# A change to a kernel

A Trainium2 kernel in Tile for eight cores. Each change is traced through the code before it is run; then its result is given, and at the end why.

## The inputs

From the reference program:

~~~python
D_MODEL = 1024
BATCH = 1
SEQ = 1024
DEPTH = 1
A_WIDTH = 256
A_GROUPS = 4
A_GDIM = A_WIDTH // A_GROUPS
CHUNK = 128
B_WIDTH = 256
POOL_WINDOWS = (2, 4, 8, 16)
B_GROUPS = len(POOL_WINDOWS)
B_GDIM = B_WIDTH // B_GROUPS
C_HEADS = 4
C_HEAD_DIM = 64
C_VDIM = 2 * C_HEAD_DIM
C_QK_WIDTH = C_HEADS * 2 * C_HEAD_DIM
C_V_WIDTH = C_HEADS * C_VDIM
Q_BLOCK = 128
N_BUCKETS = 32
MAX_EXACT = 16
MAX_DISTANCE = 128
IN_COLS = 2 * A_WIDTH + B_WIDTH + 2 * C_QK_WIDTH + C_V_WIDTH
N_BRANCH = 3
D_FF = 2816
CONV_WIDTH = 3
EPS = 1e-6
kernel_name = 'hybrid_gated_parallel_block'
_drawn_inputs = setup_float32
def setup_float32(seed: int = 0) -> dict:
    key = jax.random.key(0)
    ks = jax.random.split(key, 24)
    L, D = DEPTH, D_MODEL
    def nrm(k, shape, scale):
        return jax.random.normal(k, shape, jnp.float32) * scale
    def gain(k, shape):
        return 1.0 + nrm(k, shape, 0.05)
    return {
        'x': nrm(ks[0], (BATCH, SEQ, D), 1.0),
        'attn_norm_g': gain(ks[1], (L, D)),
        'w_in': nrm(ks[2], (L, D, IN_COLS), D ** -0.5),
        'w_gate': nrm(ks[3], (L, D, N_BRANCH * D), D ** -0.5),
        'b_gate': nrm(ks[4], (L, N_BRANCH * D), 0.01),
        'sgu_ln_g': gain(ks[5], (L, A_WIDTH)),
        'sgu_ln_b': nrm(ks[6], (L, A_WIDTH), 0.01),
        'sgu_w': nrm(ks[7], (L, A_GROUPS, CHUNK, CHUNK), CHUNK ** -0.5),
        'sgu_b': gain(ks[8], (L, A_GROUPS, CHUNK)),
        'proj_a': nrm(ks[9], (L, A_WIDTH, D), A_WIDTH ** -0.5),
        'pool_w': nrm(ks[10], (L, B_GROUPS, B_GDIM, B_GDIM), B_GDIM ** -0.5),
        'pool_scale': gain(ks[11], (L, B_WIDTH)),
        'proj_b': nrm(ks[12], (L, B_WIDTH, D), B_WIDTH ** -0.5),
        'diff_lam': nrm(ks[13], (L, 4, C_HEAD_DIM), 0.1),
        'diff_subln_g': gain(ks[14], (L, C_VDIM)),
        'proj_c': nrm(ks[15], (L, C_V_WIDTH, D), C_V_WIDTH ** -0.5),
        'w_out': nrm(ks[16], (L, D, D), D ** -0.5),
        'ffn_norm_g': gain(ks[17], (L, D)),
        'w_up': nrm(ks[18], (L, D, 2 * D_FF), D ** -0.5),
        'conv_w': nrm(ks[19], (L, CONV_WIDTH, D_FF), CONV_WIDTH ** -0.5),
        'conv_b': nrm(ks[20], (L, D_FF), 0.01),
        'w_down': nrm(ks[21], (L, D_FF, D), D_FF ** -0.5),
        'rel_bias': nrm(ks[22], (N_BUCKETS, C_HEADS), 0.5),
        'final_norm_g': gain(ks[23], (D,)),
    }
def setup_float32(seed=0):
    import zlib
    import numpy as np
    out = dict(_drawn_inputs(seed))
    spreads = {}
    factors = {'b_gate': 8.0,
     'sgu_ln_g': 4.987,
     'sgu_ln_b': 59.285,
     'sgu_b': 3.891,
     'pool_scale': 2.778,
     'diff_lam': 8.0,
     'diff_subln_g': 2.968,
     'conv_b': 24.651,
     'ffn_norm_g': 3.481}
    for name, (base, spread) in spreads.items():
        noise = np.random.default_rng([zlib.crc32(name.encode()), seed]).standard_normal(out[name].shape)
        drawn = base * np.exp(spread * noise) if base else spread * noise
        out[name] = jnp.asarray(drawn.astype(out[name].dtype))
    for name, factor in factors.items():
        out[name] = (out[name] * factor).astype(out[name].dtype)
    return out
def setup_inputs():
    return {k: jnp.asarray(v).astype(jnp.bfloat16) for k, v in setup_float32(0).items()}
~~~

## The kernel

This version passes the check below. Parts that the changes do not touch are left out, as marked.

~~~python
import math
import ml_dtypes
import numpy as np
import concourse.bass as bass
from concourse import mybir
from concourse.kernels.custom_comms.operand import DstId, remote_transfer
from concourse.libnrt import PhysicalAddress, logical_to_physical_core_id
from concourse.replica_groups import get_dma_mask_from_physical
BF = mybir.dt.bfloat16
F32 = mybir.dt.float32
ACT = mybir.ActivationFunctionType
ALU = mybir.AluOpType
AX = mybir.AxisListType
GROUP = [list(range(8))]
NBF = ml_dtypes.bfloat16
NEG = -1e30
def input_shard_spec():
    return {
        "x": (None, ("core_a", "core_b", "hbm"), None),
        "rel_bias": (None, ("core_a", "core_b")),
        "w_down": (None, "hbm", None),
        "conv_w": (None, None, "hbm"),
        "conv_b": (None, "hbm"),
    }
def _bucket(r):
    n = max(r, 0)
    if n < 16:
        return n
    v = 16 + int(np.float32(np.log(np.float32(n) / np.float32(16))) / np.float32(math.log(8.0)) * np.float32(16))
    return min(v, 31)
def _consts():
    cb = np.zeros((128, 448), np.float32)
# ... lines 33 to 36 left out
    for r in range(128):
        cb[r, 384 + r % 64] = 1.0
    oh = np.zeros((2, 33, 512), np.float32)
    for j in range(2):
        for side in range(2):
            for b in range(2):
                delta = 0 if side == 0 else 64 * (2 * j - 1)
                for n in range(127):
                    r = 128 * (1 - b) + delta + 63 - n
                    col = (side * 2 + b) * 128 + n
                    if r < 0:
                        oh[j, 32, col] = 1.0
                    else:
                        oh[j, _bucket(r), col] += 1.0
                        oh[j, 31, col] -= 1.0
    pc = np.zeros((8, 128, 40), np.float32)
    wins = (2, 4, 8, 16)
    for c in range(8):
        for p in range(128):
            for blk in range(2):
                w = wins[2 * blk + p // 64]
                for t in range(16):
                    pc[c, p, blk * 16 + t] = w / min(t + 1, w) if c == 0 else 1.0
                pc[c, p, 37 + blk] = 1.0 / w
            pc[c, p, 32] = 0.0 if c == 0 else 1.0
            odd = c % 2 == 1
            pc[c, p, 33] = 1.0 if odd else 0.0
            pc[c, p, 34] = 1.0 if (not odd and c > 0) else 0.0
            pc[c, p, 35] = 1.0 if (odd and c > 1) else 0.0
            pc[c, p, 36] = 0.0 if odd else 1.0
            pc[c, p, 39] = 0.125
    return cb.astype(NBF), oh.astype(NBF), pc
def _peer(arm, r):
    return logical_to_physical_core_id(arm.logical - arm.logical % 8 + r, arm.node_id_4)
def _mask(arm, a, b):
    return get_dma_mask_from_physical(_peer(arm, a), _peer(arm, b))
def _bits(m):
    return bin(m).count("1")
def kernel(tc, ins, outs):
    nc = tc.nc
    out = outs[0]
    V, S, G, T = nc.vector, nc.scalar, nc.gpsimd, nc.tensor
# ... lines 79 to 82 left out
    pid = nc.partition_id()
    def send(cc, arm, r, dst_rank, src, dst):
        me = arm.logical % 8
        pa = PhysicalAddress.from_phys(_peer(arm, dst_rank))
        m = _mask(arm, me, dst_rank)
        return remote_transfer(dst_ids=[DstId(rid=pa.rid, pnc=pa.pnc)], dma_engine_mask=m, remote_sem=r.sem, src=src, dst=dst)
    def a2a(dst, src):
        with tc.collective(replica_groups=GROUP, shared_outs=[dst[:]], sems=1, alternate_barrier_sems=True) as cc:
            (r,) = cc.sems
            inc = cc.remote_dma_broadcast_einops(dst[:], src[:], remote_sem=r, rearrange="R p S f -> S p R f")
            cc.wait_inc(r, inc, acquire=[dst[:]])
    def pair(dst, src):
        with tc.collective(replica_groups=GROUP, shared_outs=[dst[:]], sems=1, alternate_barrier_sems=True) as cc:
            (r,) = cc.sems
            for arm in tc.SwitchCoreId([mybir.EngineType.Pool], n=128):
                me = arm.logical % 8
                cc.remote_dma_fused([send(cc, arm, r, me ^ 1, src[:], dst[:])])
                n = _bits(_mask(arm, me, me ^ 1))
            cc.wait_inc(r, n, acquire=[dst[:]])
    loads = []
    def after(i, *deps):
        for d in deps:
            tc.add_manual_dep(
                i.ins,
                d.ins.name,
                mybir.DependencyInfo(mybir.DependencyClass.Sync, mybir.DependencyReason.DATA),
                reason="load pacing",
            )
    def order(i, dep):
        tc.add_manual_dep(
            i.ins,
            dep.ins.name,
            mybir.DependencyInfo(mybir.DependencyClass.NoSync, mybir.DependencyReason.SCHED_ONLY),
            reason="queue order",
        )
    last_small = [None]
    def chained(dst, src, dep=None):
        i = nc.sync.dma_start(dst, src)
        if dep is not None:
            after(i, dep)
        if last_small[0] is not None:
            order(i, last_small[0])
        last_small[0] = i
    def load(dst, src, gate=2, dep=None):
        i = nc.sync.dma_start(dst, src)
        if dep is not None:
            after(i, dep)
        if len(loads) >= gate:
            after(i, loads[-gate])
        loads.append(i)
        return i
    with (
        tc.sbuf_pool(name="wt", bufs=1) as wt,
        tc.sbuf_pool(name="sb", bufs=1) as sb,
        tc.sbuf_pool(name="sb2", bufs=2) as sb2,
        tc.tile_pool(name="dr", bufs=1, space=bass.MemoryType.DRAM) as dr,
    ):
        x_sb = sb.tile([128, 1024], BF, name="x_sb")
        cb = sb.tile([128, 448], BF, name="cb")
        prA = sb.tile([8, 128], BF, name="prA")
        prB = sb.tile([72, 128], BF, name="prB")
        pc = sb.tile([128, 40], F32, name="pc")
        nc.sync.dma_start(x_sb[:], ins["x"][0])
        nc.sync.dma_start(cb[:], cb_d[:])
        nc.sync.dma_start(prA[:], ins["attn_norm_g"].rearrange("o (k p) -> (o k) p", p=128))
        ident = cb[:, 0:128]
        jmat = cb[0:64, 128:256]
        tri = cb[:, 256:384]
        e2 = cb[:, 384:448]
        mhalf = sb.tile([128, 8], F32, name="mhalf")
        warm = sb.tile([128, 1], F32, name="warm")
        ones = sb.tile([1, 128], BF, name="ones")
        V.memset(mhalf[:], -0.5)
        V.memset(warm[:], 1.0)
        V.memset(ones[:], 1.0)
        dummy = sb.tile([128, 512], BF, name="dummy")
        V.memset(dummy[:], 1.0)
        G.tensor_tensor(warm[:], warm[:], mhalf[:, 0:1], op=ALU.pow)
        warm2 = sb.tile([128, 1], F32, name="warm2")
        S.activation(warm2[:], mhalf[:, 0:1], ACT.Gelu)
        wab = [wt.tile([128, 4, 768], BF, name=f"wab{i}") for i in range(2)]
        w_in = ins["w_in"][0].rearrange("(k p) n -> p k n", p=128)
        for i in range(2):
            nc.sync.dma_start(wab[i][:], w_in[:, 4 * i : 4 * i + 4, 0:768])
        wqkv = wt.tile([128, 3, 8, 128], BF, name="wqkv")
        head = pid // 2
        def load_qkv(i, **kw):
            load(wqkv[:, i, :, :], w_in[:, :, bass.ds(head * 128 + (768 + 512 * i), 128)], **kw)
        sguw = sb.tile([128, 4, 128], BF, name="sguw")
        lng = sb.tile([128, 256], BF, name="lng")
        lnb = sb.tile([128, 256], BF, name="lnb")
        bs = sb.tile([1, 512], BF, name="bs")
        nc.gpsimd.dma_start(bs[:], ins["sgu_b"].rearrange("o g t -> o (g t)"))
        relb = sb.tile([33, 1], BF, name="relb")
        V.memset(relb[:], NEG)
        nc.gpsimd.dma_start(relb[0:32, :], ins["rel_bias"][:, :])
        oh = sb.tile([33, 512], BF, name="oh")
        nc.sync.dma_start(oh[:], oh_d[bass.ds(pid % 2, 1), :, :].rearrange("o p f -> (o p) f"))
        load_qkv(1)
        dl = sb.tile([128, 256], BF, name="dl")
        nc.gpsimd.dma_start(dl[:], ins["diff_lam"].rearrange("o a d -> o (a d)").partition_broadcast(128))
        pwd = sb.tile([128, 2, 128], BF, name="pwd")
        V.memset(pwd[:], 0.0)
        pwv = ins["pool_w"][0].rearrange("(b g) c d -> g c b d", g=2)
        bgv = ins["b_gate"].rearrange("o (k p) -> (o k) p", p=128)
        rvd = dr.tile([1, 512], BF, name="rvd")
        rvs = sb.tile([1, 512], BF, name="rvs")
        hank = sb.tile([64, 4, 64], BF, name="hank")
        rvap = rvd[:]
        def load_mid(dep):
            load_qkv(0, dep=dep)
            load_qkv(2)
            order(loads[-1], loads[-2])
            last_small[0] = loads[-1]
            chained(hank[:], bass.AP(tensor=rvap.tensor, offset=rvap.offset, ap=[[1, 64], [128, 4], [1, 64]]))
        def load_small(dep):
            wgv = ins["w_gate"][0].rearrange("(k p) n -> p k n", p=128)
            load(wg[0][:], wgv[:, :, bass.ds(head * 256, 256)], dep=dep)
            order(loads[-1], last_small[0])
            last_small[0] = loads[-1]
            chained(sguw[:], ins["sgu_w"][0].rearrange("g t s -> t g s"))
            chained(lng[:], ins["sgu_ln_g"][0:1, :].partition_broadcast(128))
            chained(lnb[:], ins["sgu_ln_b"][0:1, :].partition_broadcast(128))
            for g in range(2):
                q = 64 * g
                chained(pwd[q : q + 64, :, q : q + 64], pwv[g])
            chained(pc[:], pc_d[bass.ds(pid, 1), :, :].rearrange("o p f -> (o p) f"))
        wg = [wt.tile([128, 8, 256], BF, name=f"wg{i}") for i in range(3)]
        pall = wt.tile([128, 8, 1024], BF, name="pall")
        pa, pb, pcw = pall[:, 0:2, :], pall[:, 2:4, :], pall[:, 4:8, :]
        wo = [wt.tile([128, 2, 1024], BF, name=f"wo{i}") for i in range(4)]
        fg = sb.tile([128, 1024], BF, name="fg")
# ... lines 215 to 220 left out
        def load_up(gi, half, dep=None):
            f0, nf = fgroups[gi]
            tag = {2: ("wg0", "wg1"), 3: ("wo0", "wo1"), 4: ("wab0", "wab1")}.get(gi, (f"wup{gi}_0", f"wup{gi}_1"))[half]
            w = wt.tile([128, 8, 128 * nf], BF, name=f"wup{gi}_{half}", tag=tag)
            load(w[:], wupv[:, :, bass.ds(par * 1408 + (2816 * half + 128 * f0), 128 * nf)], dep=dep)
            wup[gi][half] = w
        def load_down(gi, dep=None):
            f0, nf = fgroups[gi]
            wd = wt.tile([128, nf, 1024], BF, name=f"wdn{gi}", tag="wo2" if gi == 3 else f"wdn{gi}")
            load(wd[:], wdv[:, f0 : f0 + nf, :], dep=dep)
            wdn[gi] = wd
        def load_rest(dep, dep1):
            wgv = ins["w_gate"][0].rearrange("(k p) n -> p k n", p=128)
            for i in range(1, 3):
                load(wg[i][:], wgv[:, :, bass.ds(head * 256 + 1024 * i, 256)], dep=(None, dep1, None)[i])
                if i == 1:
                    order(loads[-1], last_small[0])
            load(pa, ins["proj_a"][0].rearrange("(k p) n -> p k n", p=128))
            load(pb, ins["proj_b"][0].rearrange("(k p) n -> p k n", p=128))
            pcv = ins["proj_c"][0].rearrange("(k p) n -> p k n", p=128)
            for i in range(2):
                load(pcw[:, 2 * i : 2 * i + 2, :], pcv[:, 2 * i : 2 * i + 2, :])
            wov = ins["w_out"][0].rearrange("(k p) n -> p k n", p=128)
            for i in range(4):
                load(wo[i][:], wov[:, 2 * i : 2 * i + 2, :])
            load_up(0, 0)
            load_up(0, 1)
            load_down(0)
            load_up(1, 0)
        def rms(x_ap, rows, name, n_out, eps=1e-6):
            junk = sb.tile([128, 1024], BF, name="junk", tag="junk")
            ss = sb.tile([rows, 1], F32, name=f"ss_{name}")
            rr = sb.tile([rows, 1], F32, name=f"rr_{name}")
            S.activation(junk[0:rows, :], x_ap, ACT.Square, scale=1.0 / 32.0, accum_out=ss[:])
            G.tensor_scalar(ss[:], ss[:], eps, None, op0=ALU.add)
            G.tensor_tensor(rr[:], ss[:], mhalf[0:rows, 0:1], op=ALU.pow)
            return rr
        with (
            tc.sbuf_pool(name="ea", bufs=1) as ea,
# ... lines 260 to 262 left out
        ):
            def mt(shape, dt=F32):
                return psM.tile(shape, dt, name="m", tag="m")
            def gt(shape, dt=F32):
                return psGt.tile(shape, dt, name="g", tag="g")
            dps = gt([128, 512])
            for i in range(7):
                T.matmul(dps[:], lhsT=dummy[:, 0:128], rhs=dummy[:], start=True, stop=True)
            gps = mt([128, 8], BF)
            T.transpose(gps[:], prA[:], cb[0:8, 0:8])
            ag = sb.tile([128, 8], F32, name="ag")
            V.tensor_copy(ag[:], gps[:])
            dg1 = sb.tile([128, 128], BF, name="dg1")
            ssx = sb.tile([128, 2], F32, name="ssx")
            rr = sb.tile([128, 1], F32, name="rr")
            junk = sb.tile([128, 1024], BF, name="junk", tag="junk")
# ... lines 279 to 282 left out
            hT = sb.tile([128, 8, 128], BF, name="hT")
            hsends = [ea.tile([128, 8, 256], BF, name=f"hsend{i}") for i in range(2)]
            halls = [ea.tile([128, 8, 256], BF, name=f"hall{i}") for i in range(2)]
            V.tensor_scalar(dg1[:], ident, rr[:, 0:1], None, op0=ALU.mult)
            def transposed(dst, src, dg, gain):
                for k0, nk, alloc in ((0, 4, mt), (4, 1, mt), (5, 3, gt)):
                    tp = alloc([128, nk, 128])
                    for k in range(nk):
                        lt = T.matmul(tp[:, k, :], lhsT=src[:, 128 * (k0 + k) : 128 * (k0 + k) + 128], rhs=dg[:], start=True, stop=True)
                    if k0 < 5:
                        ks = slice(k0, k0 + nk)
                        V.tensor_tensor(dst[:, ks, :], tp[:], gain[:, ks].unsqueeze(2).broadcast_to([128, nk, 128]), op=ALU.mult)
                    else:
                        for k in range(nk):
                            S.activation(dst[:, k0 + k, :], tp[:, k, :], ACT.Copy, scale=gain[:, k0 + k : k0 + k + 1])
                return lt
            ltr = transposed(hT, x_sb, dg1, ag)
            for i in range(6):
                dm = T.matmul(dps[:], lhsT=dummy[:, 0:128], rhs=dummy[:], start=True, stop=True)
                if i == 0:
                    after(dm, ltr)
            for hf in range(2):
                ks4 = slice(4 * hf, 4 * hf + 4)
                hsv = hsends[hf][:].rearrange("p s (k t) -> p s k t", k=4)
                for s in range(8):
                    j = s % 2
                    if s < 6:
                        cp = V.tensor_copy(hsv[:, s], hT[:, ks4, 64 * j : 64 * j + 64])
                    else:
                        cpa = S.activation(hsv[:, s], hT[:, ks4, 64 * j : 64 * j + 64], ACT.Copy)
            for br in range(3):
                order(S.dma_start(prB[8 + 2 * br : 10 + 2 * br, :], ins["b_gate"].rearrange("o (k p) -> (o k) p", p=128)[bass.ds(head * 2 + 8 * br, 2), :]), cpa)
            order(G.dma_start(prB[14:16, :], ins["pool_scale"].rearrange("o (k p) -> (o k) p", p=128)), rpow)
            order(G.dma_start(prB[0:8, :], ins["ffn_norm_g"].rearrange("o (k p) -> (o k) p", p=128)), rpow)
            order(G.dma_start(prB[16:17, :], ins["diff_subln_g"][:, :]), rpow)
            order(G.dma_start(prB[17:50, :], ins["conv_w"].rearrange("o w (f p) -> (o w f) p", p=128)), rpow)
            order(G.dma_start(prB[50:61, :], ins["conv_b"].rearrange("o (f p) -> (o f) p", p=128)), rpow)
            with tc.collective(replica_groups=GROUP, shared_outs=[halls[0][:], halls[1][:]], sems=2, alternate_barrier_sems=True) as cc:
                incs = [cc.remote_dma_broadcast_einops(halls[i][:], hsends[i][:], remote_sem=cc.sems[i], rearrange="R p S f -> S p R f") for i in range(2)]
                for i in range(2):
                    cc.wait_inc(cc.sems[i], incs[i], acquire=[halls[i][:]])
            def hav(k):
                return halls[k // 4][:].rearrange("p r (k t) -> p k r t", k=4)[:, k % 4]
            hkt = ea.tile([128, 8, 512], BF, name="hkt")
            for q in range(4):
                hk = V.tensor_copy(hkt[:, 2 * q : 2 * q + 2, :].rearrange("p k (r t) -> p k r t", r=8), halls[q // 2][:].rearrange("p r (k t) -> p k r t", k=4)[:, 2 * (q % 2) : 2 * (q % 2) + 2])
            rvp = gt([1, 512])
            T.matmul(rvp[:], lhsT=relb[:], rhs=oh[:], start=True, stop=True)
            after(S.activation(rvs[:], rvp[:], ACT.Copy), cpa)
            nc.sync.dma_start(rvd[:], rvs[:])
            load_mid(cp)
            def wabk(k, a, b):
                return wab[k // 4][:, k % 4, a:b]
            up = mt([128, 2, 128])
            for b in range(2):
                for k in range(8):
                    T.matmul(up[:, b, :], lhsT=wabk(k, 128 * b, 128 * b + 128), rhs=hT[:, k, :], start=k == 0, stop=k == 7)
            uT = ea.tile([128, 2, 128], BF, name="uT")
            S.activation(uT[:], up[:], ACT.Gelu)
            vp = gt([128, 256])
            for k in range(8):
                T.matmul(vp[:], lhsT=hT[:, k, :], rhs=wabk(k, 256, 512), start=k == 0, stop=k == 7)
            vg = ea.tile([128, 256], F32, name="vg")
            gelu1 = S.activation(vg[:], vp[:], ACT.Gelu)
            zp = mt([128, 2, 128])
            for b in range(2):
                for k in range(8):
                    T.matmul(zp[:, b, :], lhsT=wabk(k, 512 + 128 * b, 640 + 128 * b), rhs=hT[:, k, :], start=k == 0, stop=k == 7)
            zb = ea.tile([128, 2, 144], F32, name="zb")
            zl = ea.tile([128, 2, 16], F32, name="zl")
            zr = ea.tile([128, 2, 16], F32, name="zr")
            S.activation(zb[:, :, 16:144], zp[:], ACT.Copy)
            V.tensor_copy(zl[:], zb[:, :, 128:144])
            V.memset(zr[:], 0.0)
            kk = ea.tile([128, 512], BF, name="kk")
            kp2 = ea.tile([128, 512], BF, name="kp2")
            kv = ea.tile([128, 512], BF, name="kv")
            vp2 = ea.tile([128, 512], BF, name="vp2")
            kp = mt([128, 512])
            for k in range(8):
                klast = T.matmul(kp[:], lhsT=wqkv[:, 1, k, :], rhs=hav(k), start=k == 0, stop=k == 7)
            kev = V.tensor_copy(kk[:], kp[:])
            load_small(kev)
            qp = mt([128, 512])
            for k in range(8):
                qlast = T.matmul(qp[:], lhsT=wqkv[:, 0, k, :], rhs=hav(k), start=k == 0, stop=k == 7)
                if k == 0:
                    order(qlast, klast)
            qbd = ea.tile([128, 8, 128], BF, name="qbd")
            G.memset(qbd[0:64, :, 64:128], 0.0)
            G.memset(qbd[64:128, :, 0:64], 0.0)
            S.activation(qbd[0:64, :, 0:64], qp[0:64, :].rearrange("p (b t) -> p b t", b=8), ACT.Copy, scale=0.125)
            qd = V.tensor_scalar(qbd[64:128, :, 64:128], qp[64:128, :].rearrange("p (b t) -> p b t", b=8), 0.125, None, op0=ALU.mult)
            vvp = gt([128, 4, 128])
            for m in range(4):
                for k in range(8):
                    vm = T.matmul(vvp[:, m, :], lhsT=hkt[:, k, 128 * m : 128 * m + 128], rhs=wqkv[:, 2, k, :], start=k == 0, stop=k == 7)
                    if m == k == 0:
                        order(vm, qlast)
            vev = S.activation(kv[:], vvp[:].rearrange("p m d -> p (m d)"), ACT.Copy)
            with tc.collective(replica_groups=GROUP, shared_outs=[kp2[:], vp2[:], zr[:]], sems=2, alternate_barrier_sems=True) as cc:
                rk, rv = cc.sems
                for arm in tc.SwitchCoreId([mybir.EngineType.Pool], n=128):
                    me = arm.logical % 8
                    n = _bits(_mask(arm, me ^ 1, me))
                    cc.remote_dma_fused([send(cc, arm, rk, me ^ 1, kk[:], kp2[:])])
                    if me < 7:
                        cc.remote_dma_fused([send(cc, arm, rv, me + 1, zl[:], zr[:])])
                    cc.wait_inc(rk, n, acquire=[kp2[:]])
                    cc.remote_dma_fused([send(cc, arm, rv, me ^ 1, kv[:], vp2[:])])
                    if me > 0:
                        n += _bits(_mask(arm, me - 1, me))
                    cc.wait_inc(rv, n, acquire=[vp2[:], zr[:]])
            pps = gt([128, 61], BF)
            after(T.transpose(pps[:], prB[0:61, :], cb[0:61, 0:61]), qlast)
            pT = sb.tile([128, 61], F32, name="pT")
            V.tensor_copy(pT[:], pps[:])
            fgn, bgt, psc = pT[:, 0:8], pT[:, 8:14], pT[:, 14:16]
            cw, cbias = pT[:, 17:50], pT[:, 50:61]
            hbg = sb.tile([128, 6], F32, name="hbg")
            V.tensor_scalar(hbg[:], bgt, 0.5, None, op0=ALU.mult)
            sg = sb.tile([128, 1], F32, name="sg")
# ... lines 405 to 407 left out
            lpr = sb.tile([128, 2, 64], F32, name="lpr")
            after(V.tensor_tensor(lpr[:], dlv[:, :, 0, :], dlv[:, :, 1, :], op=ALU.mult), cp)
            lsum = sb.tile([128, 2], F32, name="lsum")
            V.tensor_reduce(lsum[:], lpr[:], axis=AX.X, op=ALU.add)
            lexp = sb.tile([128, 2], F32, name="lexp")
            after(S.activation(lexp[:], lsum[:], ACT.Exp), gelu1)
            cvec = sb.tile([128, 1], F32, name="cvec")
            V.memset(cvec[:], 1.0)
            V.tensor_scalar(cvec[64:128, :], lexp[64:128, 1:2], lexp[64:128, 0:1], 0.2, op0=ALU.subtract, op1=ALU.subtract)
            ysend = ea.tile([128, 8, 64], BF, name="ysend")
            yc = ea.tile([128, 8, 64], BF, name="yc")
            ss8 = sb.tile([64, 8], F32, name="ss8")
            r8 = sb.tile([64, 8], F32, name="r8")
            ks, vs = (kk, kp2), (kv, vp2)
            gsab = ea.tile([128, 8, 256], BF, name="gsab", tag="hsend0")
            gsc = ea.tile([128, 8, 128], BF, name="gsc")
            tgab = ea.tile([128, 8, 256], BF, name="tgab", tag="hall0")
            tgcc = ea.tile([128, 8, 128], BF, name="tgcc")
            tgc = ea.tile([128, 3, 8, 128], BF, name="tgc")
            last_tanh, last_exp, last_sq, last_on, last_t, last_at, last_av = [None], [None], [None], [None], [None], [None], [None]
            def gates(i):
                br, b = divmod(i, 2)
                gp = gt([128, 512])
                for k in range(8):
                    gm = T.matmul(gp[:], lhsT=wg[br][:, k, 128 * b : 128 * b + 128], rhs=hkt[:, k, :], start=k == 0, stop=k == 7)
                    if i == 5 and k == 0:
                        after(gm, last_av[0])
                dst = gsab[:, :, 64 * i : 64 * i + 64] if br < 2 else gsc[:, :, 64 * b : 64 * b + 64]
                last_tanh[0] = S.activation(dst, gp[:].rearrange("p (s t) -> p s t", s=8), ACT.Tanh, bias=hbg[:, i : i + 1], scale=0.5)
            def unpack(src, br, off, copy):
                for b in range(2):
                    o = tgc[:, br].rearrange("p (h b) (j t) -> p b h j t", b=2, j=2)[:, b]
                    u = copy(o, src[:, :, off + 64 * b : off + 64 * b + 64].rearrange("p (h j) t -> p h j t", j=2))
                return u
            acc = ea.tile([128, 8, 128], BF, name="acc")
            mg = ea.tile([128, 8, 128], BF, name="mg", tag="qbd")
            def project(pp, q, w, y, nk, dep=None):
                for b in range(4):
                    blk = 4 * q + b
                    for k in range(nk):
                        mm = T.matmul(pp[:, b, :], lhsT=w[:, k, 128 * blk : 128 * blk + 128], rhs=y(k), start=k == 0, stop=k == nk - 1)
                        if dep is not None and b == 0 and k == 0:
                            after(mm, dep)
                return pp
            def gated_ab(q):
                qs = slice(4 * q, 4 * q + 4)
                for br, w, y in ((0, pa, yaT), (1, pb, ybT)):
                    pp = pab[q][br]
                    if br == 0:
                        V.scalar_tensor_tensor(acc[:, qs], tgc[:, 0, qs], 1.0, pp, op0=ALU.add, op1=ALU.mult)
                    else:
                        tmp = sb2.tile([128, 4, 128], BF, name="gtmp")
                        V.scalar_tensor_tensor(tmp[:], tgc[:, 1, qs], 1.0, pp, op0=ALU.add, op1=ALU.mult)
                        G.tensor_tensor(acc[:, qs], acc[:, qs], tmp[:], op=ALU.add)
            reds, Ps, aTs = {}, {}, {}
            osb = ea.tile([64, 8, 128], F32, name="osb")
            def att_a(i):
                n = 64 * (i + 1)
                sp = psS.tile([128, 2, 512], F32, name="sp", tag="sp")
                for side in range(2):
                    T.matmul(sp[:, side, 0:n], lhsT=qbd[:, i, :], rhs=ks[side][:, 0:n], start=True, stop=False)
                    if i == 0:
                        T.matmul(sp[:, side, 0:64], lhsT=jmat, rhs=hank[:, 2 * side + 1, :], start=False, stop=True)
                    else:
                        T.matmul(sp[:, side, n - 128 : n], lhsT=jmat, rhs=hank[:, 2 * side : 2 * side + 2, :], start=False, stop=True)
                nm = sb2.tile([128, 1], F32, name="nm", bufs=3)
                reds[i] = V.tensor_reduce(nm[:], sp[:, :, 0:n], axis=AX.XY, op=ALU.max, negate=True)
                P = sb2.tile([128, 2, 512], BF, name="P", bufs=3)
                if i % 2 == 0:
                    V.memset(P[:, :, n : n + 64], 0.0)
                rs = sb2.tile([128, 1], F32, name="rs", bufs=3)
                last_exp[0] = S.activation(P[:, :, 0:n], sp[:, :, 0:n], ACT.Exp, bias=nm[:, 0:1], accum_out=rs[:])
                ri = sb2.tile([128, 1], F32, name="ri", bufs=3)
                V.reciprocal(ri[:], rs[:])
                C = sb2.tile([128, 64], BF, name="C", bufs=3)
                V.tensor_scalar(C[:], e2, ri[:, 0:1], cvec[:, 0:1], op0=ALU.mult, op1=ALU.mult)
                Ps[i] = (P, C)
            def att_b(i):
                P, C = Ps[i]
                m_n = (i + 2) // 2
                at = mt([128, 8, 64])
                for side in range(2):
                    for m in range(m_n):
                        T.matmul(at[:, side * m_n + m, :], lhsT=P[:, side, 128 * m : 128 * m + 128], rhs=C[:], start=True, stop=True)
                aT = sb2.tile([128, 8, 64], BF, name="aT", bufs=3)
                last_at[0] = V.tensor_copy(aT[:, 0 : 2 * m_n, :], at[:, 0 : 2 * m_n, :])
                aTs[i] = aT
            def att_c(i):
                aT = aTs[i]
                m_n = (i + 2) // 2
                ob = mt([64, 128])
                for idx in range(2 * m_n):
                    side, m = divmod(idx, m_n)
                    last_av[0] = T.matmul(ob[:], lhsT=aT[:, idx, :], rhs=vs[side][:, 128 * m : 128 * m + 128], start=idx == 0, stop=idx == 2 * m_n - 1)
                junk = sb2.tile([64, 128], F32, name="junk2")
                last_sq[0] = S.activation(junk[:], ob[:], ACT.Square, scale=1.0 / math.sqrt(128.0), accum_out=ss8[:, i : i + 1])
                S.activation(osb[:, i, :], ob[:], ACT.Copy)
            def finish(lo, hi):
                nn = hi - lo
                sl = slice(lo, hi)
                G.tensor_scalar(r8[:, sl], ss8[:, sl], 1e-5, None, op0=ALU.add)
                G.tensor_tensor(r8[:, sl], r8[:, sl], mhalf[0:64, 0:nn], op=ALU.pow)
                on = sb2.tile([64, 4, 128], BF, name="on")
                last_on[0] = V.tensor_tensor(on[:, 0:nn], osb[:, sl], r8[:, sl].unsqueeze(2).broadcast_to([64, nn, 128]), op=ALU.mult)
                ot = mt([128, 4, 64], BF)
                for i in range(nn):
                    last_t[0] = T.transpose(ot[:, i, :], on[:, i, :], cb[0:64, 0:64])
                V.tensor_scalar(ysend[:, sl, :], ot[:, 0:nn, :], sg[:, 0:1], None, op0=ALU.mult)
# ... lines 516 to 519 left out
            st = sb.tile([128, 6], F32, name="st")
            mv = sb.tile([128, 2], F32, name="mv")
            after(V.bn_stats(st[:], vg[:]), reds[6])
            V.bn_aggr(mv[:], st[:])
            vr = sb.tile([128, 1], F32, name="vr")
# ... lines 525 to 528 left out
            vn = ea.tile([128, 256], BF, name="vn")
            V.tensor_tensor(vn[:], vg[:], lnb[:], op=ALU.add)
            wsp = mt([128, 4, 128], BF)
            for g in range(4):
                T.transpose(wsp[:, g, :], sguw[:, g, :], ident)
            wsT = sb.tile([128, 4, 128], BF, name="wsT")
            V.tensor_tensor(wsT[:], wsp[:], tri.unsqueeze(1).broadcast_to([128, 4, 128]), op=ALU.mult)
            mp = gt([128, 4, 128])
            T.matmul(mp[:].rearrange("p g t -> p (g t)"), lhsT=ones[:], rhs=bs[:], start=True, stop=False)
            for g in range(4):
                T.matmul(mp[:, g, :], lhsT=vn[:, 128 * (g // 2) : 128 * (g // 2) + 128], rhs=wsT[:, g, :], start=False, stop=g == 3)
            yaT = sb.tile([128, 2, 128], BF, name="yaT")
# ... lines 541 to 554 left out
            att_b(3)
            zbc = V.tensor_copy(zb[:, :, 0:16], zr[:])
            after(zbc, reds[3])
            s2 = ea.tile([128, 2, 144], F32, name="s2")
            s4 = ea.tile([128, 2, 144], F32, name="s4")
            s8 = ea.tile([128, 144], F32, name="s8")
            s16 = ea.tile([128, 144], F32, name="s16")
            s2i = V.tensor_tensor(s2[:, :, 1:144], zb[:, :, 1:144], zb[:, :, 0:143], op=ALU.add)
            V.tensor_tensor(s4[:, :, 3:144], s2[:, :, 3:144], s2[:, :, 1:142], op=ALU.add)
            V.tensor_tensor(s8[:, 7:144], s4[:, 1, 7:144], s4[:, 1, 3:140], op=ALU.add)
            V.tensor_tensor(s16[64:128, 15:144], s8[64:128, 15:144], s8[64:128, 7:136], op=ALU.add)
            pTm = ea.tile([128, 2, 128], BF, name="pTm")
            for (ap, blk, p0) in ((s2[0:64, 0], 0, 0), (s4[64:128, 0], 0, 64), (s8[0:64], 1, 0), (s16[64:128], 1, 64)):
                p1 = p0 + 64
                V.tensor_tensor(ap[:, 16:32], ap[:, 16:32], pc[p0:p1, 16 * blk : 16 * blk + 16], op=ALU.mult)
                V.scalar_tensor_tensor(pTm[p0:p1, blk, :], ap[:, 16:144], pc[p0:p1, 37 + blk : 38 + blk], zb[p0:p1, blk, 16:144], op0=ALU.mult, op1=ALU.subtract)
            att_a(1)
            att_c(3)
# ... lines 573 to 576 left out
            at10s = psS.tile([128, 2, 512], F32, name="sp", tag="sp")
            at10 = at10s[:, 0, 0:256].rearrange("p (b t) -> p b t", b=4)
            for i in range(2):
                P, C = Ps[i]
                for side in range(2):
                    T.matmul(at10[:, 2 * i + side, :], lhsT=P[:, side, 0:128], rhs=C[:], start=True, stop=True)
            aT10 = sb2.tile([128, 8, 64], BF, name="aT", bufs=3)
            at10c = V.tensor_copy(aT10[:, 0:4, :], at10)
            ob10 = mt([64, 2, 128])
            for i in range(2):
                for side in range(2):
                    last_av[0] = T.matmul(ob10[:, i, :], lhsT=aT10[:, 2 * i + side, :], rhs=vs[side][:, 0:128], start=side == 0, stop=side == 1)
            for i in range(2):
                junk = sb2.tile([64, 128], F32, name="junk2")
                last_sq[0] = S.activation(junk[:], ob10[:, i, :], ACT.Square, scale=1.0 / math.sqrt(128.0), accum_out=ss8[:, i : i + 1])
            S.activation(osb[:, 0:2, :], ob10[:], ACT.Copy)
            finish(2, 4)
            after(last_on[0], at10c)
            finish(0, 2)
            for i in range(4):
# ... lines 597 to 599 left out
            gates(5)
            with tc.collective(replica_groups=GROUP, shared_outs=[tgcc[:], yc[:]], sems=2, alternate_barrier_sems=True) as cc:
                ry, rg = cc.sems
                iy = cc.remote_dma_broadcast_einops(yc[:], ysend[:], remote_sem=ry, rearrange="R p S f -> S p R f")
                ig = cc.remote_dma_broadcast_einops(tgcc[:], gsc[:], remote_sem=rg, rearrange="R p S f -> S p R f")
                cc.wait_inc(ry, iy, acquire=[yc[:]])
                cc.wait_inc(rg, ig, acquire=[tgcc[:]])
            gelu_warm = S.activation(warm2[:], warm[:], ACT.Sqrt)
            after(gelu_warm, last_tanh[0])
            after(gelu_warm, last_exp[0])
            after(gelu_warm, last_sq[0])
            ybps = psS.tile([128, 2, 512], F32, name="sp", tag="sp")
            ybp = ybps[:, 0, 0:256].rearrange("p (b t) -> p b t", b=2)
            ybT = sb.tile([128, 2, 128], BF, name="ybT")
# ... lines 614 to 620 left out
            q1 = psS.tile([128, 2, 512], F32, name="sp", tag="sp")
# ... lines 622 to 628 left out
            xo = [psS.tile([128, 2, 512], F32, name="sp", tag="sp")[:, 0, :], gt([128, 512])[:]]
            def w_out(n, k):
                T.matmul(xo[n], lhsT=mg[:, k, :], rhs=wo[k // 2][:, k % 2, 512 * n : 512 * n + 512], start=k == 0, stop=k == 7)
            pps2 = [project(mt([128, 4, 128]), q, pcw, lambda k: yc[:, 2 * k : 2 * k + 2, :], 4) for q in range(2)]
            for q in range(2):
                pp = pps2[q]
                gated_ab(q)
                for e in range(2):
                    k0 = 4 * q + 2 * e
                    tmp = sb2.tile([128, 2, 128], BF, name="gtmp2")
# ... lines 639 to 655 left out
            x1 = sb.tile([128, 1024], F32, name="x1")
            for n, k in [(n, k) for k in range(4) for n in range(2)] + [(n, k) for n in range(2) for k in range(4, 8)]:
                w_out(n, k)
            ssf = sb.tile([128, 2], F32, name="ssf")
            r2 = sb.tile([128, 1], F32, name="r2")
            x1b = sb.tile([128, 1024], BF, name="x1b")
            dg2 = sb.tile([128, 128], BF, name="dg2")
            for n in range(2):
                sl = slice(512 * n, 512 * n + 512)
                xb = V.scalar_tensor_tensor(x1b[:, sl], xo[n], 0.5, x_sb[:, sl], op0=ALU.mult, op1=ALU.add)
                junk = sb.tile([128, 1024], BF, name="junk", tag="junk")
# ... lines 667 to 675 left out
            hO = sb.tile([128, 8, 128], BF, name="hO")
            hP = sb.tile([128, 8, 128], BF, name="hP")
# ... lines 678 to 683 left out
            hl = sb.tile([128, 8, 2], BF, name="hl")
            V.tensor_copy(hl[:], hO[:, :, 126:128])
            rec = sb.tile([128, 8, 2], BF, name="rec")
            V.memset(rec[:], 0.0)
            with tc.collective(replica_groups=GROUP, shared_outs=[hP[:], rec[:]], sems=1, alternate_barrier_sems=True) as cc:
                (r,) = cc.sems
                for arm in tc.SwitchCoreId([mybir.EngineType.Pool], n=128):
# ... lines 691 to 699 left out
                    for t_ in tr:
                        cc.remote_dma_fused([t_])
                    cc.wait_inc(r, n, acquire=[hP[:], rec[:]])
        with tc.tile_pool(name="la", bufs=1, reuse_waits="tile") as la:
            hx = la.tile([128, 8, 260], BF, name="hx")
# ... lines 705 to 713 left out
            th = la.tile([128, 2, 8, 2], BF, name="th")
# ... lines 715 to 718 left out
            gu = la.tile([128, 11, 2, 128], BF, name="gu")
            with (
                tc.tile_pool(name="psA", bufs=8, space=bass.MemoryType.PSUM, reuse_waits="tile") as psA,
            ):
                dacc = {}
                def down(f, blk, n):
                    gi = min(f // 2, 4)
                    T.matmul(dacc[blk][n][:], lhsT=gu[:, f, blk, :], rhs=wdn[gi][:, f - 2 * gi, 512 * n : 512 * n + 512], start=f == 0, stop=f == 10)
                NOWN = 4
                def own_first(f, gp, uq):
                    gi = min(f // 2, 4)
                    fs = slice(128 * (f - 2 * gi), 128 * (f - 2 * gi) + 128)
                    for k in range(8):
                        T.matmul(gp[:, 2:130], lhsT=wup[gi][0][:, k, fs], rhs=hO[:, k, :], start=k == 0, stop=k == 7)
                    for k in range(8):
                        T.matmul(uq[:, 0, :], lhsT=wup[gi][1][:, k, fs], rhs=hO[:, k, :], start=k == 0, stop=k == 7)
                for f in range(11):
                    gi = min(f // 2, 4)
                    fo = 128 * (f - 2 * gi)
                    if f == 0:
                        fb = [(psA.tile([128, 260], F32, name="gp", tag="b"), psA.tile([128, 2, 128], F32, name="uq", tag="b")) for _ in range(NOWN)]
# ... lines 740 to 746 left out
                    else:
                        if f == NOWN:
                            dacc[1] = [psA.tile([128, 512], F32, name=f"da1{n}", tag="b") for n in range(2)]
                        gp = psA.tile([128, 260], F32, name="gp", tag="b")
                        uq = psA.tile([128, 2, 128], F32, name="uq", tag="b")
# ... lines 752 to 764 left out
                    cv = sb2.tile([128, 2, 128], F32, name="cv")
# ... lines 766 to 768 left out
                    ge = sb2.tile([128, 2, 128], F32, name="ge")
# ... lines 770 to 777 left out
                part = la.tile([128, 1024], BF, name="part")
                prec = la.tile([128, 1024], BF, name="prec")
# ... lines 780 to 782 left out
                y = la.tile([128, 1024], F32, name="y")
                ssz = la.tile([128, 3], F32, name="ssz")
                r3 = la.tile([128, 1], F32, name="r3")
# ... lines 786 to 788 left out
                for i, (c0, c1) in enumerate(cols):
                    da = psA.tile([128, c1 - c0], F32, name=f"dq{i}", tag="b")
# ... lines 791 to 798 left out
                    junk = sb.tile([128, 1024], BF, name="junk", tag="junk")
# ... lines 800 to 804 left out
            yo = la.tile([128, 1024], BF, name="yo")
# ... lines 806 to 808 left out
            gat = wt.tile([128, 8, 1024], BF, name="gat", tag="pall")
            ov = out[0].rearrange("(r p) f -> p r f", p=128)
            with tc.collective(replica_groups=GROUP, shared_outs=[gat[:]], sems=4, alternate_barrier_sems=True) as cc:
                sems = cc.sems
                for arm in tc.SwitchCoreId([mybir.EngineType.Pool, mybir.EngineType.SP, mybir.EngineType.Activation], n=128):
                    me = arm.logical % 8
                    if me == 0:
                        tot = sum(_bits(_mask(arm, p, 0)) for p in range(1, 8))
                        cc.wait_entry_barrier(synchronizes=[gat[:]])
                        for q in range(4):
                            cs = slice(256 * q, 256 * q + 256)
                            cc.wait_inc(sems[q], tot, acquire=[gat[:, :, cs]])
                            nc.sync.dma_start(ov[:, 1:8, cs], gat[:, 1:8, cs])
                        nc.scalar.dma_start(out[0, 0:128, :], yo[:])
# ... lines 823 to 827 left out
~~~

## The check

Each version is built for the chip and then run in the instruction-level simulator with its race detector on. The run must end, and the outputs must be finite and agree with the reference within bounds. A version can fail by a data race, a semaphore race, a deadlock, NaN or inf, wrong values, a read of memory that it has not written, or a refusal by the build. The simulator fills memory that was never written with NaN and refuses most reads of bytes that still belong to an earlier tile. Tile gives a tile its slot at its first write; tiles of one tag take their slots in the order in which the code first writes them, while other ready work may be reordered; a deadlock over slots is found when the kernel is built. The race detector takes semaphore waits and drains, with what follows from them, as order. Queue order serves between TensorE's matmuls and transposes, except in the row-tile case below; on another engine it does not order a compute instruction's write after an earlier compute instruction's read, whatever the distance. It also counts as data races, when nothing orders them, two engines on one PSUM bank and 32-partition quadrant, reads included; two matmuls from different row tiles of one tiling mode into one bank and quadrant; and two Pool instructions in which different Q7 cores both read or both write the same 16 partitions, the cores being counted from each operand's start partition. A wait on an engine's compute instruction covers its earlier compute instructions. Most reads of SBUF or PSUM bytes last written under another tensor's name are refused, padding included.

## Change 1, to the kernel above

~~~diff
--- before.py
+++ after.py
@@ -160,10 +160,11 @@
         G.tensor_tensor(warm[:], warm[:], mhalf[:, 0:1], op=ALU.pow)
         warm2 = sb.tile([128, 1], F32, name="warm2")
         S.activation(warm2[:], mhalf[:, 0:1], ACT.Gelu)
-        wab = [wt.tile([128, 4, 768], BF, name=f"wab{i}") for i in range(2)]
+        wabA = wt.tile([128, 8, 512], BF, name="wabA", tag="wab0")
+        wabB = wt.tile([128, 8, 256], BF, name="wabB", tag="wab1")
         w_in = ins["w_in"][0].rearrange("(k p) n -> p k n", p=128)
         for i in range(2):
-            nc.sync.dma_start(wab[i][:], w_in[:, 4 * i : 4 * i + 4, 0:768])
+            nc.sync.dma_start(wabA[:, 4 * i : 4 * i + 4, :], w_in[:, 4 * i : 4 * i + 4, 0:512])
         wqkv = wt.tile([128, 3, 8, 128], BF, name="wqkv")
         head = pid // 2
         def load_qkv(i, **kw):
@@ -193,8 +194,9 @@
             load_qkv(0, dep=dep)
             load_qkv(2)
             order(loads[-1], loads[-2])
+            load(wabB[:], w_in[:, :, 512:768])
+            order(loads[-1], loads[-2])
             last_small[0] = loads[-1]
-            chained(hank[:], bass.AP(tensor=rvap.tensor, offset=rvap.offset, ap=[[1, 64], [128, 4], [1, 64]]))
         def load_small(dep):
             wgv = ins["w_gate"][0].rearrange("(k p) n -> p k n", p=128)
             load(wg[0][:], wgv[:, :, bass.ds(head * 256, 256)], dep=dep)
@@ -297,7 +299,7 @@
                             S.activation(dst[:, k0 + k, :], tp[:, k, :], ACT.Copy, scale=gain[:, k0 + k : k0 + k + 1])
                 return lt
             ltr = transposed(hT, x_sb, dg1, ag)
-            for i in range(6):
+            for i in range(4):
                 dm = T.matmul(dps[:], lhsT=dummy[:, 0:128], rhs=dummy[:], start=True, stop=True)
                 if i == 0:
                     after(dm, ltr)
@@ -326,13 +328,9 @@
             hkt = ea.tile([128, 8, 512], BF, name="hkt")
             for q in range(4):
                 hk = V.tensor_copy(hkt[:, 2 * q : 2 * q + 2, :].rearrange("p k (r t) -> p k r t", r=8), halls[q // 2][:].rearrange("p r (k t) -> p k r t", k=4)[:, 2 * (q % 2) : 2 * (q % 2) + 2])
-            rvp = gt([1, 512])
-            T.matmul(rvp[:], lhsT=relb[:], rhs=oh[:], start=True, stop=True)
-            after(S.activation(rvs[:], rvp[:], ACT.Copy), cpa)
-            nc.sync.dma_start(rvd[:], rvs[:])
             load_mid(cp)
             def wabk(k, a, b):
-                return wab[k // 4][:, k % 4, a:b]
+                return wabA[:, k, a:b] if b <= 512 else wabB[:, k, a - 512 : b - 512]
             up = mt([128, 2, 128])
             for b in range(2):
                 for k in range(8):
@@ -342,17 +340,16 @@
             vp = gt([128, 256])
             for k in range(8):
                 T.matmul(vp[:], lhsT=hT[:, k, :], rhs=wabk(k, 256, 512), start=k == 0, stop=k == 7)
+            rvp = gt([1, 512])
+            T.matmul(rvp[:], lhsT=relb[:], rhs=oh[:], start=True, stop=True)
+            after(S.activation(rvs[:], rvp[:], ACT.Copy), cpa)
+            chained(rvd[:], rvs[:])
+            chained(hank[:], bass.AP(tensor=rvap.tensor, offset=rvap.offset, ap=[[1, 64], [128, 4], [1, 64]]))
             vg = ea.tile([128, 256], F32, name="vg")
             gelu1 = S.activation(vg[:], vp[:], ACT.Gelu)
-            zp = mt([128, 2, 128])
-            for b in range(2):
-                for k in range(8):
-                    T.matmul(zp[:, b, :], lhsT=wabk(k, 512 + 128 * b, 640 + 128 * b), rhs=hT[:, k, :], start=k == 0, stop=k == 7)
             zb = ea.tile([128, 2, 144], F32, name="zb")
             zl = ea.tile([128, 2, 16], F32, name="zl")
             zr = ea.tile([128, 2, 16], F32, name="zr")
-            S.activation(zb[:, :, 16:144], zp[:], ACT.Copy)
-            V.tensor_copy(zl[:], zb[:, :, 128:144])
             V.memset(zr[:], 0.0)
             kk = ea.tile([128, 512], BF, name="kk")
             kp2 = ea.tile([128, 512], BF, name="kp2")
@@ -379,6 +376,12 @@
                     vm = T.matmul(vvp[:, m, :], lhsT=hkt[:, k, 128 * m : 128 * m + 128], rhs=wqkv[:, 2, k, :], start=k == 0, stop=k == 7)
                     if m == k == 0:
                         order(vm, qlast)
+            zp = mt([128, 2, 128])
+            for b in range(2):
+                for k in range(8):
+                    T.matmul(zp[:, b, :], lhsT=wabk(k, 512 + 128 * b, 640 + 128 * b), rhs=hT[:, k, :], start=k == 0, stop=k == 7)
+            S.activation(zb[:, :, 16:144], zp[:], ACT.Copy)
+            V.tensor_copy(zl[:], zb[:, :, 128:144])
             vev = S.activation(kv[:], vvp[:].rearrange("p m d -> p (m d)"), ACT.Copy)
             with tc.collective(replica_groups=GROUP, shared_outs=[kp2[:], vp2[:], zr[:]], sems=2, alternate_barrier_sems=True) as cc:
                 rk, rv = cc.sems
@@ -386,10 +389,10 @@
                     me = arm.logical % 8
                     n = _bits(_mask(arm, me ^ 1, me))
                     cc.remote_dma_fused([send(cc, arm, rk, me ^ 1, kk[:], kp2[:])])
+                    cc.wait_inc(rk, n, acquire=[kp2[:]])
+                    cc.remote_dma_fused([send(cc, arm, rv, me ^ 1, kv[:], vp2[:])])
                     if me < 7:
                         cc.remote_dma_fused([send(cc, arm, rv, me + 1, zl[:], zr[:])])
-                    cc.wait_inc(rk, n, acquire=[kp2[:]])
-                    cc.remote_dma_fused([send(cc, arm, rv, me ^ 1, kv[:], vp2[:])])
                     if me > 0:
                         n += _bits(_mask(arm, me - 1, me))
                     cc.wait_inc(rv, n, acquire=[vp2[:], zr[:]])
~~~

### Trace

1. Hunks in order.
 - Hunk 1: `wab0`/`wab1`, each [128,4,768], become `wabA` [128,8,512] under tag `wab0` and `wabB` [128,8,256] under tag `wab1`. The two early loads fill only `wabA`.
 - Hunk 2: `load_mid` gains `load(wabB[:], ...)` plus an `order`, and loses the `hank` load.
 - Hunk 3: the dummy matmuls on `dps` go from 6 to 4.
 - Hunk 4: the `rvp`/`rvs`/`rvd` block leaves its place, and `wabk` gets new indexing.
 - Hunk 5: that block reappears after the `vp` matmuls, with `rvd` and `hank` both chained. The `zp` matmuls and the `zb`/`zl` copies leave.
 - Hunk 6: they reappear after the `vvp` matmuls (tag `m`).
 - Hunk 7: the `zl` send on `rv` moves behind the `rk` wait and the `kv` send.

2. Does `wabk` read the right, written bytes? `wabA` is loaded for i=0 as `[:,0:4,:]` and for i=1 as `[:,4:8,:]`, from columns 0:512, so all 8x512 are written.
 - `up` reads (128b, 128b+128): 0..128 and 128..256, both with b<=512, hence `wabA`.
 - `vp` reads 256..512; b=512 still selects `wabA[:, k, 256:512]`.
 - `zp` b=0 reads 512..640, giving `wabB[:, k, 0:128]`; b=1 reads 640..768, giving `wabB[:, k, 128:256]`.
 - `wabB` is written in full from `w_in[:, :, 512:768]`, shape [128,8,256] on both sides. Its load is traced in `load_mid(cp)`, before the `zp` matmuls, so Tile records the read-after-write.

3. Tags: who else holds `wab0` and `wab1`? `load_up(4, half)` allocates [128,8,384], or 6144 B, under those tags. The slots become max(8192,6144)=8192 and max(4096,6144)=6144. `wup4_0` waits for the `vp` reads and `wup4_1` for the later `zp` reads. The call to `load_up(4)` is on unprinted lines. `zp` itself needs nothing from that load, so no cycle forms from the printed text. `wup4_1` is filled by its own DMA over its whole tile, so no `wabB` bytes are read under the new name.

4. Space: growth is 2048 B per partition, and the total looks close, so it is added up.
 - `wt`: 8192+6144 (wab), 6144 (wqkv), 12288 (wg), 16384 (pall), 16384 (wo), 16384 (wup0, wup1, at nf=2), 12288 (wdn0-2), 6144 (wdn4) = 100352. The group widths follow from `gi = min(f // 2, 4)`.
 - `sb`: x_sb 2048, cb 896, x1 4096, junk, fg, x1b, hT, hO and hP at 2048 each, and the rest with small tiles rounded to 32 B: 31936.
 - `sb2`: P 6144, aT 3072, gtmp, on, cv and ge at 2048 each, junk2 and gtmp2 at 1024 each, C 384, scalars 288: 20128.
 - `ea`: 16384 for hsend/hall, hkt 8192, tgc 6144, osb 4096, kk/kp2/kv/vp2 4096, and the rest: 56576.
 The sum is 208992 B. The Trainium skill's page on SBUF leaves about 208 KiB after the descriptor scratch, 212992 B. About 4000 B remain for unprinted tiles. The gaps between printed lines hold mostly arithmetic on named tiles, but this remains a residual risk rather than a proven fit.

5. Load chain: is there a cycle on the SP queue? At `load_mid`, `loads` is [q1].
 - q0 depends on `cp`; with one entry there is no gate.
 - q2 is gated on q1 and ordered after q0.
 - `wabB` sees three entries, so it gates on `loads[-2]` = q0; `order(loads[-1], loads[-2])` puts it behind q2.
 - `last_small[0]` becomes `wabB`. Then `chained(rvd)` is ordered behind it, and `hank` behind `rvd`.
 - `load_small(kev)`: wg0 gates on q2, waits for `kev`, and is ordered behind `hank`.
 What does `rvd` need? `rvs`, from the `rvp` matmul on `relb` and `oh`, plus `cpa`. Neither `relb`, `oh` nor `cpa` comes behind `rvd` on SP: `oh` is loaded early, `relb` on the Pool queue, and `cpa` is an ACT copy of `hT`. `kev` needs only q1 and the gathered halls. No edge returns to `rvd`.

6. Is `hank` ordered after the store to `rvd`? DMAs on one queue give no completion order, so the `order` edge alone would not do. The read names `rvap.tensor`, the `rvd` tile itself, and is traced after the store. The access-history dependence therefore makes it a completion wait. Its span is 63+3*128+63=510, inside 512. `hank` is read only by `att_a`, traced later, and its DMA precedes those calls. The move shortens the distance between store and load but removes no wait.

7. Slots of tag `g`. The old order was dps, tp, rvp, vp, vvp; the new one is dps, tp, vp, rvp, vvp, pps. The buffer count is on an unprinted line. `dps` is written again after `ltr` while tp is already live, so one slot could not have served; there are at least two.
 - With two: `vp` takes the slot of `dps`, or of tp, once released.
 - `rvp` takes the other, released by tp's ACT copies or by the fourth dummy matmul.
 - `vvp` waits for `gelu1` or the `rvs` copy, `pps` for the other.
 `gelu1` is traced behind the `rvs` copy on ACT and depends only on `vp`. The `rvs` copy needs `rvp`, which is behind `vp` on TensorE. No loop is formed.

8. Slots of tag `m`. The old order was up, zp, kp, qp; the new one is up, kp, qp, zp. `kp` is freed by `kev`, `up` by the `uT` Gelu, and `qp` by the ACT and Vector copies into `qbd`. Could `zp` be waiting for a slot whose reader waits for `zp`? The `qp` readers need only `qbd`, whose G.memsets cover disjoint blocks. `zp` also waits for `wabB`, which waits for q0, which `qp` needed anyway. Later `m` tiles need keys from the collective, which needs `zl` and so `zp`; they come after `zp` in first-write order. Closed.

9. Inside `zp`, b=0 runs k 0..7 with start at 0, then b=1 starts in the same bank. The second start clears bits across the bank, but group b=0 is already complete and its data stays. `zp` is 1024 B, in one bank of its own, read once by ACT into `zb[:, :, 16:144]`; Vector then copies `zb[:, :, 128:144]` to `zl`, traced after the write. `zbc` writes columns 0:16 later, disjointly. `qbd`, `kv` and `vev` are untouched by the move.

10. Collective counts. `rk` receives only from me^1: n. `rv` receives from me^1 and, for me>0, from me-1.
 - me=0: wait n, sends kv to 1 and zl to 1.
 - me=3: `rv` expects mask(2,3)+mask(2,3), both from core 2.
 - me=4: mask(5,4)+mask(3,4); core 3 sends zl since 3<7.
 - me=7: sends no zl, expects kv and zl from 6.
 `rv` still has one wait at the full total, so arrival order cannot satisfy it early. Is there a cycle? Every core sends `kk` before any wait, so every `rk` wait is met; both `rv` sends then precede the `rv` wait. The last wait chain is acyclic. `zr` is zeroed by `V.memset(zr[:], 0.0)` before the collective that lists it in `shared_outs`, so that write still comes before remote data.

11. Fewer dummy matmuls: i=0..3 still has the `after(dm, ltr)` at i=0. `dps` is never read, and the loss touches only clock warmth.

12. Weighing: the riskiest new access is the `zp` read of `wabB`, closed by `load(wabB[:], w_in[:, :, 512:768])` being traced in `load_mid` before it. Next is `hank` right behind `rvd`, closed by the shared DRAM tile. The remaining doubt is the 2048 B growth against a margin near 4000 B, with unprinted tiles. No fault follows from the printed lines; a pass is forecast.

Verdict before the run: it passes the check (chance of passing: 86 in 100).

### Result

The version passed the check.

## Why change 1 passed

A near version produced NaN or inf:

~~~text
concourse.bass_interp.WorkerFailure: Worker process crashed during simulation: 1 (exit code 1), 2 (exit code 1), 3 (exit code 1), 4 (exit code 1), 5 (exit code 1), 6 (exit code 1), 7 (exit code 1), 8 (exit code 1)
Worker 1 raised bass_rust.NonfiniteError: rvd_154 has 16384 nan elements, 100%
(The other workers' errors are in this exception's `raised`, and on stderr.)
~~~

From that version to this one:

~~~diff
--- before.py
+++ after.py
@@ -198,5 +198,4 @@
             order(loads[-1], loads[-2])
             last_small[0] = loads[-1]
-            chained(hank[:], bass.AP(tensor=rvap.tensor, offset=rvap.offset, ap=[[1, 64], [128, 4], [1, 64]]))
         def load_small(dep):
             wgv = ins["w_gate"][0].rearrange("(k p) n -> p k n", p=128)
@@ -345,5 +344,6 @@
             T.matmul(rvp[:], lhsT=relb[:], rhs=oh[:], start=True, stop=True)
             after(S.activation(rvs[:], rvp[:], ACT.Copy), cpa)
-            nc.sync.dma_start(rvd[:], rvs[:])
+            chained(rvd[:], rvs[:])
+            chained(hank[:], bass.AP(tensor=rvap.tensor, offset=rvap.offset, ap=[[1, 64], [128, 4], [1, 64]]))
             vg = ea.tile([128, 256], F32, name="vg")
             gelu1 = S.activation(vg[:], vp[:], ACT.Gelu)
~~~

The easiest place to break is the bias table's trip through DRAM. `rvd` is written once, by `chained(rvd[:], rvs[:])`, and read once, by `chained(hank[:], ...)`.

The code now issues the store first and the read after it. Both name the same tile, since the read is built from `rvap.tensor`. Tile tracks dependencies through a tile's access history, so the read becomes dependent on the store. The Trainium skill's page on DMA says that queue position would not be enough: a DMA that reads what an earlier one wrote needs its completion.

The near version keeps the `hank` read inside `load_mid`, called before `rvp` is computed and before the `rvd` store. At that point no earlier write of `rvd` exists, so nothing makes the read wait for the store. Its message names `rvd_154` with 16384 NaN elements, 100%. The read's pattern `[[1, 64], [128, 4], [1, 64]]` has 64 × 4 × 64 = 16384 elements, so the whole read met unwritten DRAM. The rule comes from the code's order and the simulator's NaN fill.

The other moved read, `wabB`, keeps its load in `load_mid`, ahead of the `zp` matmuls. On a chip the near version's read would likewise have no wait on the store (not run).

The trace in hindsight. Step 6 decided it: the store is traced before the read of the same DRAM tile.

Step 8: "Later `m` tiles need keys from the collective" is false for `wsp`, an `mt` tile whose transposes read only `sguw` and `ident`. The conclusion survives, since `zp`'s first write and its reader need no later `m` tile.

Step 10: "me=0: wait n, sends kv to 1" is false. `cc.wait_inc` here only declares a count and holds no send; later accesses of `kp2` wait for it. The per-slot totals are right.

The step 4 sum recounts to 208992 B, leaving about 3,800 B of about 212,800; its doubt about unprinted tiles is settled, because the version was built. Steps 3 and 7 rested partly on left-out lines: the `load_up(4)` calls and the buffer count.

To carry over. When a change delays the store of a DRAM staging tile, check that every read of that tile is also issued after the store in the code, including reads inside helper functions called earlier; otherwise no access-history dependence holds the read.
